# Expert weight streaming: a new home slot for each expert's first up-projection unit, and a reordered load sequence

A Trainium2 kernel in raw Bass, reviewed for correctness before it was run.

## The reference

~~~python
import math
import jax
import jax.numpy as jnp
from jax import lax
import numpy as np
D_MODEL = 1024
BATCH = 1
SEQ = 256
DEPTH = 2
GRID_W = 64
CTX_LEN = 256
HEADS_A = 4
HD_A = 64
VD_A = 2 * HD_A
WIDTH_A = HEADS_A * VD_A
HEADS_B = 4
KV_HEADS_B = 2
REP_B = HEADS_B // KV_HEADS_B
HD_B = 64
WIDTH_B = HEADS_B * HD_B
WINDOW = 128
BLOCK = 128
CONV_CH = 256
CONV_K = 31
MIX_WIDTH = WIDTH_A + WIDTH_B + CONV_CH
SEG_QA = HEADS_A * 2 * HD_A
SEG_KA = HEADS_A * 2 * HD_A
SEG_VA = HEADS_A * VD_A
SEG_QB = HEADS_B * HD_B
SEG_KB = KV_HEADS_B * HD_B
SEG_VB = KV_HEADS_B * HD_B
SEG_UC = 2 * CONV_CH
IN_WIDTH = SEG_QA + SEG_KA + SEG_VA + SEG_QB + SEG_KB + SEG_VB + SEG_UC
SPLIT_POINTS = (SEG_QA,
                SEG_QA + SEG_KA,
                SEG_QA + SEG_KA + SEG_VA,
                SEG_QA + SEG_KA + SEG_VA + SEG_QB,
                SEG_QA + SEG_KA + SEG_VA + SEG_QB + SEG_KB,
                SEG_QA + SEG_KA + SEG_VA + SEG_QB + SEG_KB + SEG_VB)
N_EXPERTS = 16
N_GROUPS = 4
EXPERTS_PER_GROUP = N_EXPERTS // N_GROUPS
TOP_K = 2
EXPERT_FF = 512
ROPE_BASE = 10000.0
EPS = 1e-6
NEG_INF = -1e30
kernel_name = 'hybrid_diffusion_parallel_heads_moe'
def rmsnorm(x, g):
    xf = x.astype(jnp.float32)
    y = xf * lax.rsqrt(jnp.mean(xf * xf, axis=-1, keepdims=True) + EPS)
    return (y * g.astype(jnp.float32)).astype(x.dtype)
def modulate(h, shift, scale):
    return h * (1 + scale) + shift
def axial_rope_tables(n_tok, head_dim):
    rows = n_tok // GRID_W
    row = jnp.repeat(jnp.arange(rows, dtype=jnp.float32), GRID_W)
    col = jnp.tile(jnp.arange(GRID_W, dtype=jnp.float32), rows)
    pos = jnp.stack([row, col], axis=-1)
    n_freq = head_dim // 4
    inv = ROPE_BASE ** (-jnp.arange(n_freq, dtype=jnp.float32) / n_freq)
    ang = pos[:, :, None] * inv[None, None, :]
    return jnp.cos(ang), jnp.sin(ang)
def apply_axial_rope(x, cos, sin):
    shp = x.shape
    nf = shp[-1] // 4
    xr = x.reshape(shp[:-1] + (2, 2, nf))
    x1 = xr[..., 0, :]
    x2 = xr[..., 1, :]
    bshape = (1, shp[1]) + (1,) * (x.ndim - 3) + (2, nf)
    c = cos.reshape(bshape).astype(x.dtype)
    s = sin.reshape(bshape).astype(x.dtype)
    out = jnp.stack([x1 * c - x2 * s, x2 * c + x1 * s], axis=-2)
    return out.reshape(shp)
def diff_softmax_attend(q, k, v, lam):
    s = jnp.einsum('bqhmd,bkhmd->bhmqk', q, k).astype(jnp.float32) * (HD_A ** -0.5)
    p = jax.nn.softmax(s, axis=-1)
    a = p[:, :, 0] - lam * p[:, :, 1]
    return jnp.einsum('bhqk,bkhe->bqhe', a.astype(v.dtype), v)
def diff_attention_latent(q, k_all, v_all, lam):
    B, S = q.shape[:2]
    nb = S // BLOCK
    qb = jnp.moveaxis(q.reshape((B, nb, BLOCK) + q.shape[2:]), 1, 0)
    ob = lax.map(lambda qi: diff_softmax_attend(qi, k_all, v_all, lam), qb)
    return jnp.moveaxis(ob, 0, 1).reshape(B, S, HEADS_A, VD_A)
def diff_head_norm(o, g, lambda_init):
    of = o.astype(jnp.float32)
    y = of * lax.rsqrt(jnp.mean(of * of, axis=-1, keepdims=True) + EPS) * g.astype(jnp.float32)
    y = y * (1.0 - lambda_init)
    return y.reshape(o.shape[:2] + (WIDTH_A,)).astype(o.dtype)
def sink_softmax(scores, sink):
    full = jnp.concatenate([scores, jnp.broadcast_to(sink, scores.shape[:-1] + (1,))], axis=-1)
    return jax.nn.softmax(full, axis=-1)[..., :-1]
def window_sink_gqa_latent(q, k, v, kc, vc, sink):
    B, S = q.shape[:2]
    C = kc.shape[1]
    nb = S // BLOCK
    scale = HD_B ** -0.5
    qb = q.reshape(B, nb, BLOCK, KV_HEADS_B, REP_B, HD_B)
    pad = ((0, 0), (BLOCK, BLOCK), (0, 0), (0, 0))
    kp = jnp.pad(k, pad).reshape(B, nb + 2, BLOCK, KV_HEADS_B, HD_B)
    vp = jnp.pad(v, pad).reshape(B, nb + 2, BLOCK, KV_HEADS_B, HD_B)
    kband = jnp.concatenate([kp[:, :-2], kp[:, 1:-1], kp[:, 2:]], axis=2)
    vband = jnp.concatenate([vp[:, :-2], vp[:, 1:-1], vp[:, 2:]], axis=2)
    s_loc = jnp.einsum('bnqgrd,bnkgd->bngrqk', qb, kband).astype(jnp.float32) * scale
    blk = jnp.arange(nb)[:, None]
    qpos = blk * BLOCK + jnp.arange(BLOCK)[None, :]
    kpos = (blk - 1) * BLOCK + jnp.arange(3 * BLOCK)[None, :]
    valid = (jnp.abs(qpos[:, :, None] - kpos[:, None, :]) <= WINDOW) & (kpos >= 0)[:, None, :] & (kpos < S)[:, None, :]
    s_loc = jnp.where(valid[None, :, None, None], s_loc, NEG_INF)
    s_ctx = jnp.einsum('bnqgrd,bkgd->bngrqk', qb, kc).astype(jnp.float32) * scale
    sk = sink.astype(jnp.float32).reshape(KV_HEADS_B, REP_B)[None, None, :, :, None, None]
    p = sink_softmax(jnp.concatenate([s_ctx, s_loc], axis=-1), sk)
    p_ctx = p[..., :C].astype(v.dtype)
    p_loc = p[..., C:].astype(v.dtype)
    o = jnp.einsum('bngrqk,bkgd->bnqgrd', p_ctx, vc) + jnp.einsum('bngrqk,bnkgd->bnqgrd', p_loc, vband)
    return o.reshape(B, S, WIDTH_B)
def sink_gqa_context(q, k, v, sink):
    B, C = q.shape[:2]
    qg = q.reshape(B, C, KV_HEADS_B, REP_B, HD_B)
    s = jnp.einsum('bqgrd,bkgd->bgrqk', qg, k).astype(jnp.float32) * (HD_B ** -0.5)
    sk = sink.astype(jnp.float32).reshape(KV_HEADS_B, REP_B)[None, :, :, None, None]
    p = sink_softmax(s, sk)
    o = jnp.einsum('bgrqk,bkgd->bqgrd', p.astype(v.dtype), v)
    return o.reshape(B, C, WIDTH_B)
def conv_module(u, w, b, ln_g, ln_b):
    a, g = jnp.split(u, 2, axis=-1)
    z = a * jax.nn.sigmoid(g)
    z = lax.conv_general_dilated(z, w[:, None, :], window_strides=(1,),
                                 padding=[(CONV_K // 2, CONV_K // 2)],
                                 dimension_numbers=('NWC', 'WIO', 'NWC'),
                                 feature_group_count=CONV_CH) + b
    zf = z.astype(jnp.float32)
    mu = jnp.mean(zf, axis=-1, keepdims=True)
    var = jnp.mean(jnp.square(zf - mu), axis=-1, keepdims=True)
    zn = (zf - mu) * lax.rsqrt(var + EPS) * ln_g.astype(jnp.float32) + ln_b.astype(jnp.float32)
    return jax.nn.silu(zn).astype(u.dtype)
def grouped_moe(h, router_w, router_bias, w1, w3, w2):
    n = h.shape[0]
    s = jax.nn.sigmoid((h @ router_w).astype(jnp.float32))
    biased = s + router_bias.astype(jnp.float32)
    grp = lax.top_k(biased.reshape(n, N_GROUPS, EXPERTS_PER_GROUP), TOP_K)[0].sum(-1)
    g_sel = jnp.argmax(grp, axis=-1)
    in_grp = (jnp.arange(N_EXPERTS) // EXPERTS_PER_GROUP)[None, :] == g_sel[:, None]
    _, idx = lax.top_k(jnp.where(in_grp, biased, -jnp.inf), TOP_K)
    sel = jnp.take_along_axis(s, idx, axis=-1)
    wts = sel / jnp.sum(sel, axis=-1, keepdims=True)
    combine = jnp.sum(jax.nn.one_hot(idx, N_EXPERTS, dtype=jnp.float32) * wts[..., None], axis=1).astype(h.dtype)
    out = jnp.zeros_like(h)
    for e in range(N_EXPERTS):
        he = (jax.nn.silu(h @ w1[e]) * (h @ w3[e])) @ w2[e]
        out = out + combine[:, e:e + 1] * he
    return out
def setup_inputs(seed: int = 0) -> dict:
    key = jax.random.key(seed)
    ks = jax.random.split(key, 24)
    D = D_MODEL
    def nrm(k, shape, s):
        return jax.random.normal(k, shape, jnp.float32) * s
    return {
        'x': nrm(ks[0], (BATCH, SEQ, D), 1.0),
        'c': nrm(ks[1], (BATCH, D), 1.0),
        'ctx': nrm(ks[2], (BATCH, CTX_LEN, D), 1.0),
        'c_ctx': nrm(ks[3], (D,), 1.0),
        'w_ada': nrm(ks[4], (DEPTH, D, 6 * D), 0.5 * D ** -0.5),
        'b_ada': nrm(ks[5], (DEPTH, 6 * D), 0.02),
        'g_mix': 1.0 + nrm(ks[6], (DEPTH, D), 0.05),
        'w_in': nrm(ks[7], (DEPTH, D, IN_WIDTH), D ** -0.5),
        'diff_lambda': nrm(ks[8], (DEPTH, 4, HD_A), 0.1),
        'diff_norm_g': 1.0 + nrm(ks[9], (DEPTH, VD_A), 0.05),
        'attn_sink': nrm(ks[10], (DEPTH, HEADS_B), 0.5),
        'conv_w': nrm(ks[11], (DEPTH, CONV_K, CONV_CH), CONV_K ** -0.5),
        'conv_b': nrm(ks[12], (DEPTH, CONV_CH), 0.02),
        'conv_ln_g': 1.0 + nrm(ks[13], (DEPTH, CONV_CH), 0.05),
        'conv_ln_b': nrm(ks[14], (DEPTH, CONV_CH), 0.02),
        'w_out': nrm(ks[15], (DEPTH, MIX_WIDTH, D), MIX_WIDTH ** -0.5),
        'g_ffn': 1.0 + nrm(ks[16], (DEPTH, D), 0.05),
        'router_w': nrm(ks[17], (D, N_EXPERTS), D ** -0.5),
        'router_bias': nrm(ks[18], (N_EXPERTS,), 0.01),
        'w1': nrm(ks[19], (DEPTH, N_EXPERTS, D, EXPERT_FF), D ** -0.5),
        'w3': nrm(ks[20], (DEPTH, N_EXPERTS, D, EXPERT_FF), D ** -0.5),
        'w2': nrm(ks[21], (DEPTH, N_EXPERTS, EXPERT_FF, D), EXPERT_FF ** -0.5),
        'g_final': 1.0 + nrm(ks[22], (D,), 0.05),
    }
def reference(x, c, ctx, c_ctx, w_ada, b_ada, g_mix, w_in, diff_lambda, diff_norm_g, attn_sink,
              conv_w, conv_b, conv_ln_g, conv_ln_b, w_out, g_ffn, router_w, router_bias, w1, w3, w2, g_final):
    B, S, D = x.shape
    C = ctx.shape[1]
    cos, sin = axial_rope_tables(S, HD_A)
    xc = ctx
    silu_c = jax.nn.silu(c)
    silu_cc = jax.nn.silu(c_ctx)
    for l in range(DEPTH):
        last = l == DEPTH - 1
        mod = (silu_c @ w_ada[l] + b_ada[l]).reshape(B, 6, D)
        modc = (silu_cc @ w_ada[l] + b_ada[l]).reshape(6, D)
        h = modulate(rmsnorm(x, g_mix[l]), mod[:, 0, None], mod[:, 1, None])
        hc = modulate(rmsnorm(xc, g_mix[l]), modc[0], modc[1])
        qa, ka, va, qb, kb, vb, uc = jnp.split(h @ w_in[l], SPLIT_POINTS, axis=-1)
        qa_c, ka_c, va_c, qb_c, kb_c, vb_c, uc_c = jnp.split(hc @ w_in[l], SPLIT_POINTS, axis=-1)
        qa = apply_axial_rope(qa.reshape(B, S, HEADS_A, 2, HD_A), cos, sin)
        ka = apply_axial_rope(ka.reshape(B, S, HEADS_A, 2, HD_A), cos, sin)
        va = va.reshape(B, S, HEADS_A, VD_A)
        ka_c = ka_c.reshape(B, C, HEADS_A, 2, HD_A)
        va_c = va_c.reshape(B, C, HEADS_A, VD_A)
        qb = apply_axial_rope(qb.reshape(B, S, HEADS_B, HD_B), cos, sin)
        kb = apply_axial_rope(kb.reshape(B, S, KV_HEADS_B, HD_B), cos, sin)
        vb = vb.reshape(B, S, KV_HEADS_B, HD_B)
        kb_c = kb_c.reshape(B, C, KV_HEADS_B, HD_B)
        vb_c = vb_c.reshape(B, C, KV_HEADS_B, HD_B)
        lambda_init = 0.8 - 0.6 * math.exp(-0.3 * l)
        dl = diff_lambda[l].astype(jnp.float32)
        lam = jnp.exp(jnp.sum(dl[0] * dl[1])) - jnp.exp(jnp.sum(dl[2] * dl[3])) + lambda_init
        k_all = jnp.concatenate([ka_c, ka], axis=1)
        v_all = jnp.concatenate([va_c, va], axis=1)
        o_a = diff_head_norm(diff_attention_latent(qa, k_all, v_all, lam), diff_norm_g[l], lambda_init)
        o_b = window_sink_gqa_latent(qb, kb, vb, kb_c, vb_c, attn_sink[l])
        o_c = conv_module(uc, conv_w[l], conv_b[l], conv_ln_g[l], conv_ln_b[l])
        x = x + mod[:, 2, None] * (jnp.concatenate([o_a, o_b, o_c], axis=-1) @ w_out[l])
        if not last:
            o_ac = diff_head_norm(diff_softmax_attend(qa_c.reshape(B, C, HEADS_A, 2, HD_A), ka_c, va_c, lam),
                                  diff_norm_g[l], lambda_init)
            o_bc = sink_gqa_context(qb_c.reshape(B, C, HEADS_B, HD_B), kb_c, vb_c, attn_sink[l])
            o_cc = conv_module(uc_c, conv_w[l], conv_b[l], conv_ln_g[l], conv_ln_b[l])
            xc = xc + modc[2] * (jnp.concatenate([o_ac, o_bc, o_cc], axis=-1) @ w_out[l])
        h2 = modulate(rmsnorm(x, g_ffn[l]), mod[:, 3, None], mod[:, 4, None])
        if last:
            tokens = h2.reshape(B * S, D)
        else:
            h2c = modulate(rmsnorm(xc, g_ffn[l]), modc[3], modc[4])
            tokens = jnp.concatenate([h2.reshape(B * S, D), h2c.reshape(B * C, D)], axis=0)
        y = grouped_moe(tokens, router_w, router_bias, w1[l], w3[l], w2[l])
        x = x + mod[:, 5, None] * y[:B * S].reshape(B, S, D)
        if not last:
            xc = xc + modc[5] * y[B * S:].reshape(B, C, D)
    return rmsnorm(x, g_final)
_drawn_inputs = setup_inputs
def setup_inputs(seed=0):
    import zlib
    import numpy as np
    out = dict(_drawn_inputs(seed))
    spreads = {}
    factors = {'diff_lambda': 2.881,
     'attn_sink': 25.563,
     'conv_b': 6.345,
     'conv_ln_g': 3.389,
     'conv_ln_b': 8.0,
     'diff_norm_g': 3.422}
    for name, (base, spread) in spreads.items():
        noise = np.random.default_rng([zlib.crc32(name.encode()), seed]).standard_normal(out[name].shape)
        drawn = base * np.exp(spread * noise) if base else spread * noise
        out[name] = jnp.asarray(drawn.astype(out[name].dtype))
    for name, factor in factors.items():
        out[name] = (out[name] * factor).astype(out[name].dtype)
    return out
~~~

## The kernel before

This version passed the check below.

Parts that the change does not touch are left out, as marked.

~~~python
import itertools
import math
from contextlib import ExitStack
import concourse.bass as bass
import numpy as np
from concourse import mybir
P = 128
D = 1024
KD = D // P
S_LAT = 256
S_CTX = 256
TOK = S_LAT + S_CTX
TILES = TOK // P
DEPTH = 2
GRID_W = 64
HD = 64
BLK_A, BLK_B = 4, 2
BLK = BLK_A + BLK_B
VW = 512 + 128
CH = 256
KCONV = 31
PADC = KCONV // 2
E_N, E_G, E_F = 16, 4, 512
SLOT = 32
SLOT_BITS = SLOT.bit_length() - 1
NG = P // SLOT
NW = D // NG
NCF = E_F // P
BMAX = 2 * TOK // SLOT + E_N
CB = BMAX + 4
PEEL = 4
ROWS_N = 23
EPS = 1e-6
BIG = 1e30
NO_ROW = 1 << 20
WINDOW = 128
CHUNK = 512
QUADS = 6 * D // CHUNK // 4
OUT_N = D // CHUNK
RING = 6
GROUPS = 3
EXTRA = 3 * GROUPS - RING
LATE = (1, 1)
C_ID, C_TRI, C_ONE = 0, 128, 256
C_ROPE = 384
C_MASK = C_ROPE + 2 * 128
C_I16 = C_MASK + 2 * 256
C_I4 = C_I16 + 16
C_TOK = C_I4 + 4
C_SLOT = C_TOK + TILES
C_COL = C_SLOT + P
C_LT = C_COL + CB
C_Q = C_LT + 16 + E_N
C_RW = C_Q + 1
C_RB = C_RW + KD * E_N
C_SINK = C_RB + E_N
C_W = C_SINK + DEPTH * 4
def routed(l):
    return TOK if l < DEPTH - 1 else S_LAT
def lambda_init(l):
# ... lines 61 to 105 left out
COLUMNS = ((0, 4, 1, 5, 2, 6, 3, 7), (0, 1, 2, 3))
SUMS_AFTER = {("va", 0): "mu", ("va", 2): "var"}
# ... lines 108 to 190 left out
                    put(("h2T", l, step[1], h))
            else:
                put(("rt", l, step[1]))
        put(("rk", l))
        put(("tb", l))
    return plan, uses
def ring_plan():
    uses, at, front, experts = [0] * (RING + EXTRA), 0, [], []
    for l in range(DEPTH):
        row = {}
        for name in front_units(l):
            row[name] = (at, uses[at])
            uses[at] += 1
            at = (at + 1) % RING
        front.append(row)
        groups = [[(at + 3 * g_ + w) % RING for w in range(3)] for g_ in range(2)] + [list(range(RING, RING + EXTRA))]
        experts.append((groups, list(uses)))
        for e in range(E_N):
            for x in groups[e % GROUPS]:
                uses[x] += 1
        at = (at + 3) % RING
    return front, experts
def in_jobs(l):
    q_tiles = TILES if l == 0 else 2
    return ([("uc", f) for f in (2, 3, 0, 1)] + [("ka", t) for t in range(TILES)] + [("b", t) for t in range(TILES)]
            + [("va", t) for t in range(TILES)] + [("qa", t) for t in range(q_tiles)])
def by_column(job):
    return job[0] in ("ka", "qa") and job[1] >= S_LAT // P
def is_staged(job):
    return job[0] in ("ka", "b", "qa") and not by_column(job)
def quad_after(l, job):
    last_of = {"uc": (0, 1), "ka": (0, 2)}
    last = {j[0]: j for j in in_jobs(l)}
    return last_of.get(job[0]) if l == 0 and last[job[0]] == job else None
def front_units(l):
    out = [("half", 0, j) for j in range(2)] if l == 0 else [("ada",) + (LATE[0], 4 * LATE[1] + j) for j in range(4)]
    for seg in ("uc", "ka", "b", "va", "qa"):
        if l == 0 and seg == "uc":
            out += [("half", 1, j) for j in range(2)]
        out.insert(0 if l and seg == "uc" else len(out), (seg,))
        job = [j for j in in_jobs(l) if j[0] == seg][-1]
# ... lines 232 to 241 left out
def t_jobs(l):
    return [(n, m) for n, (_, u) in enumerate(units_of(l)) for m in range(1 if u < BLK_A else 2)]
def attention_steps(l):
    units, tj = units_of(l), t_jobs(l)
# ... lines 246 to 250 left out
    def fill(count):
        nonlocal k
        while count and dense and (dense[0][0] == "A" or dense[0][1] in heads_out):
            out.append(dense[0] + (k,))
            k, count = k + 1, count - 1
# ... lines 256 to 259 left out
    for n in range(len(units)):
# ... lines 261 to 264 left out
        if n:
            fill(per_unit)
        out += [("T", x) for x, (a, _) in enumerate(tj) if a == n]
        out += [("O", x) for x, (a, _) in enumerate(tj) if a == n - 1]
        if l == 0 and n == 5:
# ... lines 270 to 288 left out
def hybrid_moe_kernel(nc, A):
    fp32, i32 = mybir.dt.float32, mybir.dt.int32
    ALU, ACT, AX = mybir.AluOpType, mybir.ActivationFunctionType, mybir.AxisListType
    PLAN, USES = bank_plan()
    ctx = ExitStack()
    with ctx:
        def sb(name, shape, dt=fp32):
            return ctx.enter_context(nc.sbuf_tensor(name, shape, dt))
        def sem(name):
            return ctx.enter_context(nc.semaphore(name))
# ... lines 299 to 301 left out
        HT = sb("HT", [P, KD, TOK])
        XG = sb("XG", [P, TILES + 2, D])
        X = XG[:, 0:TILES]
        gate = XG[:, TILES:TILES + 2]
        cst = sb("cst", [P, C_W])
        SC = sb("SC", [P, KD, 32])
        PC = sb("PC", [P, DEPTH, ROWS_N])
        NC = sb("NC", [P, DEPTH, 5])
        CW = sb("CW", [P, 2, DEPTH * KCONV])
# ... lines 311 to 316 left out
        AB = sb("AB", [P, DEPTH, 2, 2, KD])
        FA = sb("FA", [P, 2, 2, KD])
        RM = sb("RM", [P, 2, KD, E_N])
        LB = sb("LB", [P, 2, E_N])
# ... lines 321 to 333 left out
        AW = 2560 + 2 * 3072 + 1024 + 1144 + 1024 + 3840
# ... lines 335 to 343 left out
        V = cut(TILES * VW, 0).rearrange("p (t w) -> p t w", t=TILES)
        qT = cut(BLK * TOK).rearrange("p (b t) -> p b t", b=BLK)
        kT = cut(BLK * TOK).rearrange("p (b t) -> p b t", b=BLK)
        G = cut(2 * TOK).rearrange("p (c t) -> p c t", c=2)
        ZP_AT = at[0]
# ... lines 349 to 351 left out
        PB = cut(2048, S1).rearrange("p (b m k) -> p b m k", b=2, m=2)
        aT = cut(1024).rearrange("p (b k) -> p b k", b=2)
        WM = [piece[:, 0:KD * 2 * E_N].rearrange("p (k c e) -> p k c e", k=KD, c=2) for piece in (area[:, at[0]:at[0] + KD * 2 * E_N], acc[:, 0])]
        O = [cut(BLK * P), area[:, ZP_AT:ZP_AT + BLK * P]]
        RT = cut(1024, S1).rearrange("p (b k) -> p b k", b=2)
        ST = cut(1024).rearrange("p (b k) -> p b k", b=2)
# ... lines 358 to 363 left out
        YS = cut(TILES * D, 0).rearrange("p (t d) -> p t d", t=TILES)
        bias0 = cut(512)
        CR = cut(128)
        CRS = cut(128)
        ROWS_AT = at[0]
        PR = cut(128)
        CWR = cut(256)
        DL = cut(DEPTH * 4 * HD).rearrange("p (l a d) -> p l a d", l=DEPTH, a=4)
# ... lines 372 to 374 left out
        DLP = cut(DEPTH * 2 * HD).rearrange("p (l a d) -> p l a d", l=DEPTH, a=2)
# ... lines 376 to 378 left out
        HTR_AT = at[0]
        hTr = cut(2 * KD * P).rearrange("p (b k t) -> p b k t", b=2, k=KD)
        R_AT = at[0]
        RW = TILES * E_N
        e_s, e_b, e_t = (cut(RW).rearrange("p (t e) -> p t e", e=E_N) for _ in range(3))
        OH = cut(2 * RW).rearrange("p (k t e) -> p k t e", k=2, e=E_N)
        oh = [OH[:, k] for k in range(2)]
        e_2 = cut(2 * RW).rearrange("p (k t e) -> p k t e", k=2, e=E_N)
        MM = cut(RW).rearrange("p (t e) -> p t e", e=E_N)
        PM = cut((TILES + 1) * E_N).rearrange("p (t e) -> p t e", e=E_N)
# ... lines 389 to 400 left out
        PAY = cut(2 * TILES * 2).rearrange("p (k t w) -> p k t w", k=2, w=2)
# ... lines 402 to 406 left out
        TG = cut(CB).bitcast(i32)
        TS = cut(CB).bitcast(i32)
        TW = cut(CB)
# ... lines 410 to 413 left out
        YM_AT = at[0]
# ... lines 415 to 419 left out
        EX_AT = max(at[0], 2816)
        PO = cut(2 * TILES * P, 0).rearrange("p (a s) -> p a s", s=P)
        CO = cut(2 * TILES * CB).rearrange("p (a c) -> p a c", c=CB)
        RH = cut(2 * TILES * 2 * CB).rearrange("p (a w c) -> p a w c", w=2, c=CB)
        assert at[0] <= EX_AT
        UNIT = KD * CHUNK
# ... lines 426 to 428 left out
        YB = [area[:, c:c + D] for c in (3 * D // 2, 5 * D // 2, 7 * D // 2, HTR_AT + D)]
        assert EX_AT >= 2 * D and U7_AT >= 9 * D // 2
        YA = cut(TILES * D, U7_AT).rearrange("p (t d) -> p t d", t=TILES)
        GFIN = area[:, AW - NW - D:AW - NW]
        G4 = area[:, AW - NW:AW]
        SQ = [area[:, c:c + D] for c in range(HTR_AT, HTR_AT + TILES * D, D)]
        SQ[1] = YA[:, 1]
        assert YM_AT <= AW - NW - D
        ps = ctx.enter_context(nc.psum_tensor("ps", [P, 8, CHUNK], fp32))
        B_W13, B_W2 = 2, 3
        modD = nc.dram_tensor("mod_rows", [DEPTH, 2, 6 * D], fp32).ap()
        h2D = [nc.dram_tensor(f"h2_rows_{l}", [routed(l), D], fp32).ap() for l in range(DEPTH)]
        yD = [nc.dram_tensor(f"expert_rows_{l}", [2 * routed(l), D], fp32).ap() for l in range(DEPTH)]
# ... lines 442 to 512 left out
        sidx_set = sems("scatter_rows_set", DEPTH)
        sp_passed = sem("sp_waits_passed")
        pe_passed = sem("pe_waits_passed")
        pool_passed = sem("pool_waits_passed")
# ... lines 517 to 535 left out
        def barrier(e, n):
            e.drain().then_inc(phase, 1)
            e.wait_ge(phase, 4 * n)
        def hold(e, semaphore, value, passed):
            e.wait_ge(semaphore, value)
            e.sem_inc(passed, 1)
# ... lines 542 to 546 left out
        MODS = [(l, q) for l in range(DEPTH) for q in range(QUADS)]
        def bias_of(n):
            return bias0 if n == 0 else bias12[:, n % 2] if n < QUADS else G[:, 1, 0:CHUNK] if MODS[n] != LATE else bias12[:, 0]
        IN_COL = {"qa": 0, "ka": 1, "va": 2, "b": 3, "uc": 4}
        FRONT, EXPERTS = ring_plan()
        extra = [HT[:].rearrange("p k t -> p (k t)"), area[:, U7_AT:U7_AT + UNIT]]
        def unit_of_slot(x):
            return ring[:, x] if x < RING else extra[x - RING].rearrange("p (k n) -> p k n", k=KD)
        def is_spare(l, e, turn, w):
            return isinstance(turn, int) and (e, w) == (GROUPS, 0)
        def spare_of(l):
            if l == DEPTH - 1:
                return [XG[:, 2:TILES + 2].rearrange("p t d -> p (t d)").rearrange("p (k n) -> p k n", k=KD)]
            return [piece.rearrange("p (k n) -> p k n", k=KD // 2) for piece in (gate.rearrange("p c d -> p (c d)"), area[:, AW - UNIT // 2:AW])]
        def unit_of_ada(x):
            return ring[:, x].rearrange("p k n -> p (k n)").rearrange("p (k n) -> p k n", k=2)
        def w2_of_slot(x):
            if pieces(x) == 2:
                halves = area[:, EX_AT:EX_AT + 2 * piece_step].rearrange("p (a n) -> p a n", a=2)[:, :, 0:UNIT // 2]
            else:
                halves = unit_of_slot(x).rearrange("p (a k) n -> p a (k n)", a=2)
            return halves.rearrange("p a (k n) -> p a k n", k=2)
        def slot(l, n):
            return FRONT[l][n][0]
        def use(l, n):
            return FRONT[l][n][1]
        def arrived(e, l, n):
            e.wait_ge(ring_full[slot(l, n)], 16 * (use(l, n) + 1))
        def expert_slots(l, e):
            return EXPERTS[l][0][e % GROUPS]
        def expert_uses(l, e, x, turn=0):
            return EXPERTS[l][1][x] + e // GROUPS + turn
        def pieces(x):
            return 2 if x == RING + EXTRA - 1 else 1
        def landed(l, e, x, turn=0):
            return 16 * pieces(x) * (expert_uses(l, e, x, turn) + 1)
        def ffn_gain(l):
            return acc.rearrange("p c t -> p (c t)") if l == 0 else gate[:, 1]
        def ffn_rows(l, cnd):
            if l:
                return X[:, 2:4]
            rows = ring[:, EXPERTS[l][0][1][0]].rearrange("p k n -> p (k n)")
            return rows[:, cnd * 2 * D:(cnd + 1) * 2 * D].rearrange("p (v d) -> p v d", v=2)
        out_v = A["out"].rearrange("b (t p) d -> p (b t) d", p=P)
        w_ada_v = A["w_ada"].rearrange("l (k p) n -> l p k n", p=P)
        w_in_v = A["w_in"].rearrange("l (k p) n -> l p k n", p=P)
        w_out_v = A["w_out"].rearrange("l (k p) n -> l p k n", p=P)
        w2_v = A["w2"].rearrange("l e (p k) n -> l e p k n", p=P)
        block = ctx.enter_context(nc.Block())
        @block.sync
        def _(sp):
            def load(l, n, src):
                if use(l, n):
                    sp.wait_ge(ring_free[slot(l, n)], use(l, n))
                dst = unit_of_ada(slot(l, n)) if n[0] == "ada" else ring[:, slot(l, n)]
                sp.dma_start(dst, src).then_inc(ring_full[slot(l, n)], 16)
            sp.dma_start(X[:, 0:2], A["x"].rearrange("b (t p) d -> p (b t) d", p=P)).then_inc(x_in, 16)
            sp.dma_start(X[:, 2:4], A["ctx"].rearrange("b (t p) d -> p (b t) d", p=P)).then_inc(x_in, 16)
            for l in range(DEPTH):
                names = front_units(l)
                if l == 0:
                    names.insert(2, names.pop(names.index(("uc",))))
                for name in names:
                    if l and name == ("ada", LATE[0], 4 * LATE[1] + 2):
                        sp.wait_ge(y_in[1], 16 * l)
                    if name[0] == "half":
                        h, w = name[1:]
                        src = w_ada_v[0, :, :, w * D + h * CHUNK:w * D + (h + 1) * CHUNK]
                    elif name[0] == "ada":
                        q, j = divmod(name[2], 4)
                        src = w_ada_v[name[1], :, 2 * j:2 * j + 2, q * 4 * CHUNK:(q + 1) * 4 * CHUNK]
                    elif name[0] == "out":
                        src = w_out_v[l, :, :, name[1] * CHUNK:(name[1] + 1) * CHUNK]
                    else:
                        src = w_in_v[l, :, :, IN_COL[name[0]] * CHUNK:(IN_COL[name[0]] + 1) * CHUNK]
                    load(l, name, src)
                    if l == 0 and name == ("half", 1, 1):
                        sp.dma_start(rows_in[:, late_rows], A["rows"][:, late_rows]).then_inc(par2_in, 16)
                        sp.dma_start(cst[:, late_cst], A["cst"][:, late_cst]).then_inc(cst2_in, 16)
                def load_expert(e, turn, at_e, which=(0, 1, 2)):
                    peeled, last = isinstance(turn, int), l == DEPTH - 1
                    for w in which:
                        x = expert_slots(l, e)[w]
                        if peeled and e == 1 and w == 0 and l == 0:
                            sp.wait_ge(h2_done[l], routed(l) // P)
                        if peeled and e == 2 and w == 0:
                            sp.wait_ge(x_add[l], routed(l) // P)
                            if last:
                                for j in range(NG):
                                    c0 = 5 * D + j * NW
                                    sp.dma_start(G4[SLOT * j:SLOT * (j + 1)], modD[l, 0:1, c0:c0 + NW].broadcast_to([SLOT, NW])).then_inc(gate2_in, 16)
                                sp.dma_start(GFIN, A["g_final"].rearrange("(a n) -> a n", a=1).broadcast_to([P, D])).then_inc(fin_g, 16)
                        if peeled and e == 2 and w == (2 if last else 1):
                            sp.wait_ge(pl_done, l + 1)
                            sp.wait_ge(h2_out[l], 16 * (routed(l) // P))
                            sp.wait_ge(gath[l][0], 16)
                        n = expert_uses(l, e, x, turn)
                        if not (peeled and e < 2):
                            ey, wy = (e - 1, w + 1) if w < 2 else (e, 0)
                            if peeled and last:
                                ey, wy = {(2, 2): (2, 1), (3, 0): (2, 0), (3, 1): (3, 0), (3, 2): (2, 2)}.get((e, w), (ey, wy))
                            y = expert_slots(l, ey)[wy]
                            hold(sp, ring_full[y], landed(l, ey, y, turn), sp_passed)
                        if is_spare(l, e, turn, w):
                            sp.wait_ge(h2_done[l] if last else x_add[l], routed(l) // P)
                        elif not isinstance(n, int) or n > 0:
                            hold(sp, ring_free[x], n, sp_passed)
                        src = A["w13"][l, bass.ds(at_e, 1), w].squeeze(0) if w < 2 else w2_v[l, bass.ds(at_e, 1)].squeeze(0)
                        if is_spare(l, e, turn, w) and not last:
                            for a, signal in enumerate((spare_in, ring_full[x])):
                                sp.dma_start(spare_of(l)[a], src[:, KD // 2 * a:KD // 2 * (a + 1)]).then_inc(signal, 16)
                        elif w < 2:
                            sp.dma_start(spare_of(l)[0] if is_spare(l, e, turn, w) else unit_of_slot(x), src).then_inc(ring_full[x], 16)
                        elif pieces(x) == 1:
                            sp.dma_start(unit_of_slot(x).rearrange("p k n -> p (k n)"), src.rearrange("p k n -> p (k n)")).then_inc(ring_full[x], 16)
                        else:
                            for a in range(2):
                                sp.dma_start(w2_of_slot(x)[:, a], src[:, 2 * a:2 * a + 2]).then_inc(ring_full[x], 16)
                for e in range(GROUPS - 1):
                    load_expert(e, 0, e)
                if l == 0:
                    load_expert(2, 0, 2)
                    load_expert(3, 0, 3)
                else:
                    load_expert(2, 0, 2, (0, 1))
                    load_expert(3, 0, 3, (0,))
                    load_expert(2, 0, 2, (2,))
                    load_expert(3, 0, 3, (1, 2))
                with sp.Fori(1, (E_N - 1) // GROUPS) as i:
                    for q in range(GROUPS):
                        load_expert(1 + q, i, 3 * i + 1 + q)
                for cnd in range(2 if l == 0 else 0):
                    sp.dma_start(gate[:, cnd], modD[l, cnd:cnd + 1, 5 * D:6 * D].broadcast_to([P, D])).then_inc(gate2_in, 16)
            sp.wait_ge(fin_o, 3)
            sp.dma_start(out_v[:, 1, 0:D // 2], X[:, 1, 0:D // 2]).then_inc(stored, 16)
        @block.gpsimd
        def _(pool):
            g = nc.gpsimd
            chain = [0]
            def link(ins):
                chain[0] += 1
                ins.then_inc(pool_chain, 1)
                pool.wait_ge(pool_chain, chain[0])
            g.memset(half[:], -0.5)
            g.memset(SC[:], 0.0)
            pool.drain().then_inc(setup, 1)
            def rsqrt(out, s_, m_, n):
                link(g.tensor_scalar(m_, s_, 1.0 / n, EPS, ALU.mult, ALU.add))
                return g.tensor_tensor(out, m_, half[:].to_broadcast(list(out.shape)), ALU.pow)
# ... lines 696 to 698 left out
            def load_bias(n):
                l_, q = MODS[n]
                if n == 0:
                    for h in range(2):
                        for w in range(2):
                            for c in range(4):
                                col = w * D + h * CHUNK + c * P
                                pool.dma_start(bias0[32 * c:32 * c + 32, h * NW + w * P:h * NW + (w + 1) * P],
                                               A["b_ada"][0:1, col:col + P].broadcast_to([32, P])).then_inc(bias_in[0], 16)
                    return
                for j in range(4):
                    col = (4 * q + j) * CHUNK
                    pool.dma_start(bias_of(n)[32 * j:32 * j + 32, :],
                                   A["b_ada"][l_:l_ + 1, col:col + CHUNK].broadcast_to([32, CHUNK])).then_inc(bias_in[n % 3], 16)
            def store_mod(n):
                l_, q = MODS[n]
                for j in range(4):
                    col = (4 * q + j) * CHUNK
                    pool.dma_start(modD[l_, :, col:col + CHUNK], mst_of(MODS[n])[32 * j:32 * j + 2, :]).then_inc(mod_out[MODS[n]], 16)
            def load_ffn_rows(l):
                if l == 0:
                    x = EXPERTS[l][0][1][0]
                    pool.wait_ge(ring_free[x], EXPERTS[l][1][x])
                for cnd in range(2 if l == 0 else 1):
                    for v in range(2):
                        pool.dma_start(ffn_rows(l, cnd)[:, v], modD[l, cnd:cnd + 1, (3 + v) * D:(4 + v) * D].broadcast_to([P, D])).then_inc(bc_in[l], 16)
                pool.dma_start(ffn_gain(l), A["g_ffn"][l:l + 1, :].broadcast_to([P, D])).then_inc(bc_in[l], 16)
            for l in range(DEPTH):
                nq = TILES if l == 0 else 2
# ... lines 728 to 752 left out
                for cnd in range(conds):
                    pool.dma_start(gate[:, cnd], modD[l, cnd:cnd + 1, 2 * D:3 * D].broadcast_to([P, D])).then_inc(gate_in[l], 16)
                if l:
                    n = MODS.index((1, 2))
# ... lines 757 to 769 left out
                link(g.memset(xg[:], 0.0))
                pool.wait_ge(pl_done, l + 1)
                pool.wait_ge(h2_out[l], 16 * nq)
                h2_rows = h2D[l].rearrange("t (q n) -> (t q) n", q=NG)
                y_rows = yD[l].rearrange("t (q n) -> (t q) n", q=NG)
                def gather(n, r, made_=0):
# ... lines 776 to 780 left out
                    else:
                        g.tensor_copy(at_, TG[:, bass.ds(n, 1)]).then_inc(gidx_set[l], 1)
                        hold(pool, gidx_set[l], made_ + 1, pool_passed)
                    pool.indirect_dma_start(xg[:, r * NW:(r + 1) * NW], None, h2_rows, bass.IndirectOffsetOnAxis(ap=at_, axis=0),
                                            bounds_check=routed(l) * NG - 1, oob_is_err=False).then_inc(gath[l][r], 16)
                def scatter(m, r):
                    if not isinstance(m, int):
                        hold(pool, scat[l][r], pool.snap(sent) * 8, pool_passed)
                    g.tensor_copy(sidx[r], TS[:, bass.ds(m, 1)]).then_inc(sidx_set[l], 1)
                    hold(pool, sidx_set[l], m + 1, pool_passed)
                    hold(pool, y_rdy[l], m + 2, pool_passed)
                    pool.indirect_dma_start(y_rows, bass.IndirectOffsetOnAxis(ap=sidx[r], axis=0), ym[:, r * NW:(r + 1) * NW], None,
                                            bounds_check=2 * routed(l) * NG - 1, oob_is_err=False).then_inc(scat[l][r], 16)
                for n in range(PEEL):
                    gather(n, n % 2)
# ... lines 796 to 822 left out
        def _(act):
# ... lines 824 to 833 left out
            for l in range(DEPTH):
# ... lines 835 to 965 left out
                def second(i):
                    act.wait_ge(x_add[l], i + 1)
                    s.activation(H2[:, i], X[:, i], ACT.Square, accum_out=ss[:, i:i + 1]).then_inc(ss2[l], 1)
                for st_ in attention_steps(l):
# ... lines 970 to 979 left out
                def store_h2(i):
                    act.wait_ge(h2_done[l], i + 1)
                    act.dma_start(h2D[l].rearrange("(t p) d -> t p d", p=P)[i], H2[:, i]).then_inc(h2_out[l], 16)
                def columns(i):
                    if i >= 2:
# ... lines 985 to 1009 left out
                hold(act, scat[l][1], odd, act_passed)
                act.wait_ge(ring_free[RING + 1], expert_uses(l, E_N - 2, RING + 1) + 1)
                for i in range(2):
                    act.dma_start(YA[:, i], y_v[:, i, 0]).then_inc(ya_in[i], 16)
# ... lines 1014 to 1029 left out
        def _(dve):
# ... lines 1031 to 1100 left out
            def combine_first(l, i):
                if i == 0 and l == 0:
                    dve.wait_ge(gate2_in, 32)
                dve.wait_ge(ya_in[i], 16 * (l + 1))
                if l == 0:
# ... lines 1106 to 1131 left out
            for l in range(DEPTH):
# ... lines 1133 to 1340 left out
                def add_half(i, h):
# ... lines 1342 to 1350 left out
                    if h == OUT_N - 1:
                        dve.drain().then_inc(x_add[l], 1)
                def take_dense(step):
                    if step[0] == "A":
# ... lines 1355 to 1388 left out
                def make_h2(i):
# ... lines 1390 to 1392 left out
                    dve.drain()
                    v.tensor_tensor(H2[:, i], hn[:, i % 2], ffn_rows(l, cnd)[:, 0], ALU.add).then_inc(h2_done[l], 1)
                for i in range(nq - 2):
                    make_h2(i)
# ... lines 1397 to 1413 left out
                def over(x_, n):
                    return x_[:, 0:nq].unsqueeze(2).to_broadcast([P, nq, n])
                def consts(c0, n):
                    return cst[:, c0:c0 + n].unsqueeze(1).to_broadcast([P, nq, n])
                dve.wait_ge(sig_done[l], 1)
# ... lines 1419 to 1538 left out
                v.tensor_scalar(TG[:], TS[:], NG * NO_ROW + NG * routed(l) - 1, None, ALU.bitwise_and)
                dve.drain().then_inc(pl_done, 1)
                dve.drain().then_inc(nb_ready, 1)
                dve.sem_inc(y_rdy[l], 1)
# ... lines 1543 to 1547 left out
                def copy_x(n):
                    if isinstance(n, int):
                        dve.wait_ge(gath[l][n % 2], 16 * (n // 2) + 16)
                        at_ = n % 2 * NW
                    else:
# ... lines 1553 to 1557 left out
                def copy_y(m):
# ... lines 1559 to 1566 left out
                    if l == 0:
                        v.tensor_copy(dst, ps[:, B_W2, 0:NW]).then_inc(y_rdy[l], 1)
                    else:
                        v.tensor_tensor(dst, ps[:, B_W2, 0:NW], G4, ALU.mult).then_inc(y_rdy[l], 1)
                def step(b):
                    turn_x(b + 1)
                    hold(dve, si_rdy[l], b + 1, dve_passed)
                    v.scalar_tensor_tensor(gg, sg, TW[:, bass.ds(b, 1)], ps[:, B_W13, P:2 * P], ALU.mult, ALU.mult).then_inc(g_rdy[l], 1)
                    if not isinstance(b, int) or b:
                        copy_y(b - 1)
# ... lines 1577 to 1579 left out
                if l:
                    dve.wait_ge(gate2_in, 32 + 16 * NG)
                copy_x(0)
                turn_x(0)
# ... lines 1584 to 1601 left out
                if l == DEPTH - 1:
                    dve.wait_ge(fin_g, 16)
                    for i in range(2):
                        dve.wait_ge(rs_done, TILES * DEPTH + i + 1)
                        for half in (slice(0, D // 2), slice(D // 2, D)):
                            v.scalar_tensor_tensor(X[:, i, half], X[:, i, half], rstd[:, i:i + 1], GFIN[:, half], ALU.mult, ALU.mult).then_inc(fin_o, 1)
                if l == DEPTH - 1:
                    barrier(dve, bar(l, 6))
        @block.tensor
        def _(pe):
# ... lines 1612 to 1648 left out
            def ada_part(l, q, k):
# ... lines 1650 to 1658 left out
                if k == KD - 1:
                    made(last, key)
                    pe.drain().then_inc(ring_free[x], 1)
                elif k % 2:
                    last.then_inc(ring_free[x], 1)
            def ada(l, q):
                for k in range(KD):
                    ada_part(l, q, k)
            def ada_half(h):
                key = ("ada", 0, 0, h)
                claim(pe, key)
                for w in range(2):
# ... lines 1671 to 1675 left out
                    if w == 0:
                        last.then_inc(ring_free[x], 1)
                made(last, key)
                pe.drain().then_inc(ring_free[x], 1)
            def half_columns(h):
                key = ("modc", 0, h)
# ... lines 1682 to 1686 left out
            for l in range(DEPTH):
# ... lines 1688 to 1757 left out
                for x_, job in enumerate(jobs):
# ... lines 1759 to 1761 left out
                    if l == 0 and seg == "uc":
                        conv_part(x_, KD // 2)
                        if x_ < 3:
                            continue
                        pe.drain().then_inc(ring_free[slot(l, (seg,))], 1)
                        conv_weights()
                        pe.wait_ge(cst2_in, 16)
# ... lines 1769 to 1791 left out
                    if x_ == len(jobs) - 1 or jobs[x_ + 1][0] != seg:
                        pe.drain().then_inc(ring_free[slot(l, (seg,))], 1)
                    if l and job == jobs[3]:
                        for k in range(KD - 4, KD):
# ... lines 1796 to 1880 left out
                def columns(i):
                    pe.wait_ge(x_add[l], i + 1)
                    for h in range(2):
                        key = ("h2T", l, i, h)
# ... lines 1885 to 1897 left out
                for st_ in route_steps(l):
                    if st_[0] == "W":
                        for k in range(KD):
                            out_part(*st_[1:], k)
                        pe.drain().then_inc(ring_free[slot(l, ("out", st_[2]))], 1)
                    elif st_[0] == "T":
                        columns(st_[1])
# ... lines 1905 to 1923 left out
                pe.reg_mov(done, 0)
                def w2_product(b, sl, until=None, free=()):
                    pe.wait_ge(gt_rdy[l], b)
                    pe.wait_ge(y_rdy[l], b)
                    if until is not None:
                        pe.wait_ge(ring_full[sl], until)
                    w = w2_of_slot(sl)
                    for k in range(NCF):
                        lhsT = gT[:, k * SLOT:(k + 1) * SLOT]
                        for j in range(NG):
                            last = mm(ps[SLOT * j:SLOT * (j + 1), B_W2, 0:NW], lhsT, w[:, k // 2, k % 2, j * NW:(j + 1) * NW], k == 0, k == NCF - 1)
                            if k * NG + j < len(free):
                                last.then_inc(ring_free[free[k * NG + j]], 1)
                    last.then_inc(w2_full[l], 1)
                def step(slots, prev_slot, waits, free=(), first=False, up=None, release=None):
                    b = pe.snap(done)
                    if not first:
                        hold(pe, g_rdy[l], b, pe_passed)
                    pe.wait_ge(xt_rdy[l], b + 1)
                    if waits:
                        for q in range(2):
                            pe.wait_ge(ring_full[slots[q]], waits[q])
                    half = NG // 2
                    up = up or [[unit_of_slot(x)] for x in slots[:2]]
                    for k in range(KD):
                        lhsT = xT[:, k * SLOT:(k + 1) * SLOT]
                        for j in range(NG):
                            last = mm(ps[SLOT * j:SLOT * (j + 1), B_W13, 0:NW], lhsT,
                                      up[j // half][k * len(up[j // half]) // KD][:, k % (KD // len(up[j // half])), j % half * NW:(j % half + 1) * NW],
                                      k == 0, k == KD - 1)
                            if k * NG + j < len(free):
                                last.then_inc(ring_free[free[k * NG + j]], 1)
                    last.then_inc(w13_full[l], 1)
                    if not first:
                        w2_product(b, prev_slot, waits[2] if waits else None)
                        if release is not None:
                            pe.drain().then_inc(ring_free[release], 1)
                    pe.reg_add(done, done, 1)
                def expert(e, turn, at_e, first=False):
                    sl, before = expert_slots(l, e), expert_slots(l, e - 1)
                    waits = [landed(l, e, x, turn) for x in sl[:2]]
                    free, release = [], None
                    if not first:
                        waits.append(landed(l, e - 1, before[2], turn))
                        free = [before[0], before[1]]
                        if l == DEPTH - 1 or isinstance(turn, int) and e < GROUPS:
                            release = before[2]
                        elif not isinstance(turn, int):
                            free.append(expert_slots(l, e - 2)[2])
                    else:
                        waits.append(None)
                    blocks = pe.value_load(nb[0:1, bass.ds(at_e, 1)], min_val=1, max_val=TOK // SLOT)
                    up = [spare_of(l) if is_spare(l, e, turn, w) else [unit_of_slot(sl[w])] for w in range(2)]
                    if l == 0 and is_spare(l, e, turn, 0):
                        pe.wait_ge(spare_in, 16)
                    step(sl, before[2], waits, free, first, up, release)
                    with pe.If(blocks > 1):
                        hold(pe, ring_full[sl[2]], landed(l, e, sl[2], turn), pe_passed)
                        with pe.Fori(1, blocks):
                            step(sl, sl[2], None, up=up)
                expert(0, 0, 0, True)
                for e in range(1, GROUPS + 1):
                    expert(e, 0, e)
                with pe.Fori(1, (E_N - 1) // GROUPS) as i:
                    for q in range(GROUPS):
                        expert(1 + q, i, 3 * i + 1 + q)
                b = pe.snap(done)
                last_e = E_N - 1
                sl = expert_slots(l, last_e)
                w2_product(b, sl[2], landed(l, last_e, sl[2]), [sl[0], sl[1]] + ([] if l == DEPTH - 1 else [expert_slots(l, last_e - 1)[2]]))
                pe.drain().then_inc(ring_free[sl[2]], 1)
                barrier(pe, bar(l, 5))
                if l == DEPTH - 1:
                    barrier(pe, bar(l, 6))
_NAMES = ["x", "c", "ctx", "c_ctx", "w_ada", "b_ada", "w_in", "w_out", "g_ffn", "w2", "g_final"]
def kernel(**inputs):
# ... lines 2000 to 2003 left out
    for name in _NAMES:
        a = np.ascontiguousarray(inputs[name])
        arrays[f"in_{name}"] = a
        A[name] = nc.dram_tensor(f"in_{name}", a.shape, mybir.dt.from_np(a.dtype), kind="ExternalInput").ap()
    arrays["in_w13"] = up_weights(inputs)
    A["w13"] = nc.dram_tensor("in_w13", arrays["in_w13"].shape, mybir.dt.float32, kind="ExternalInput").ap()
    arrays["in_cst"] = constants(inputs)
    arrays["in_rows"] = parameter_rows(inputs)
    A["rows"] = nc.dram_tensor("in_rows", arrays["in_rows"].shape, mybir.dt.float32, kind="ExternalInput").ap()
    A["cst"] = nc.dram_tensor("in_cst", arrays["in_cst"].shape, mybir.dt.float32, kind="ExternalInput").ap()
    A["out"] = nc.dram_tensor("out", (1, S_LAT, D), mybir.dt.float32, kind="ExternalOutput").ap()
# ... lines 2015 to 2017 left out
~~~

## The change

Expert 3's first unit lies in spare memory, so the slot that expert 0's first unit leaves stays empty until expert 6. The change books expert 3's first unit on expert 2's slot semaphores and moves every later first unit one group back, so expert 4 can take expert 0's slot as soon as it is free. In its loop the sync engine then loads each expert's first unit ahead of the previous expert's `w2`, and every load in the loop still follows one particular earlier load's landing. `first_home`, `first_of` and `expert_uses` keep the slot choice and the use counts equal on the loading and the consuming side.

~~~diff
--- before.py
+++ after.py
@@ -205,12 +205,14 @@
         front.append(row)
         groups = [[(at + 3 * g_ + w) % RING for w in range(3)] for g_ in range(2)] + [list(range(RING, RING + EXTRA))]
         experts.append((groups, list(uses)))
         for e in range(E_N):
-            for x in groups[e % GROUPS]:
+            for x in [groups[first_home(e)][0]] + groups[e % GROUPS][1:]:
                 uses[x] += 1
         at = (at + 3) % RING
     return front, experts
+def first_home(e):
+    return e if e < GROUPS else (e - 1) % GROUPS
 def in_jobs(l):
     q_tiles = TILES if l == 0 else 2
     return ([("uc", f) for f in (2, 3, 0, 1)] + [("ka", t) for t in range(TILES)] + [("b", t) for t in range(TILES)]
             + [("va", t) for t in range(TILES)] + [("qa", t) for t in range(q_tiles)])
@@ -571,11 +573,16 @@
         def use(l, n):
             return FRONT[l][n][1]
         def arrived(e, l, n):
             e.wait_ge(ring_full[slot(l, n)], 16 * (use(l, n) + 1))
-        def expert_slots(l, e):
-            return EXPERTS[l][0][e % GROUPS]
+        def first_of(e, turn):
+            return first_home(e) if isinstance(turn, int) else (e - 1) % GROUPS
+        def expert_slots(l, e, turn=0):
+            groups = EXPERTS[l][0]
+            return [groups[first_of(e, turn)][0]] + groups[e % GROUPS][1:]
         def expert_uses(l, e, x, turn=0):
+            if x in [g_[0] for g_ in EXPERTS[l][0]] and not (isinstance(turn, int) and e < GROUPS):
+                return EXPERTS[l][1][x] + (e - 1) // GROUPS + turn + (1 if first_of(e, turn) == GROUPS - 1 else 0)
             return EXPERTS[l][1][x] + e // GROUPS + turn
         def pieces(x):
             return 2 if x == RING + EXTRA - 1 else 1
         def landed(l, e, x, turn=0):
@@ -622,60 +629,63 @@
                     load(l, name, src)
                     if l == 0 and name == ("half", 1, 1):
                         sp.dma_start(rows_in[:, late_rows], A["rows"][:, late_rows]).then_inc(par2_in, 16)
                         sp.dma_start(cst[:, late_cst], A["cst"][:, late_cst]).then_inc(cst2_in, 16)
-                def load_expert(e, turn, at_e, which=(0, 1, 2)):
-                    peeled, last = isinstance(turn, int), l == DEPTH - 1
-                    for w in which:
-                        x = expert_slots(l, e)[w]
-                        if peeled and e == 1 and w == 0 and l == 0:
-                            sp.wait_ge(h2_done[l], routed(l) // P)
-                        if peeled and e == 2 and w == 0:
-                            sp.wait_ge(x_add[l], routed(l) // P)
-                            if last:
-                                for j in range(NG):
-                                    c0 = 5 * D + j * NW
-                                    sp.dma_start(G4[SLOT * j:SLOT * (j + 1)], modD[l, 0:1, c0:c0 + NW].broadcast_to([SLOT, NW])).then_inc(gate2_in, 16)
-                                sp.dma_start(GFIN, A["g_final"].rearrange("(a n) -> a n", a=1).broadcast_to([P, D])).then_inc(fin_g, 16)
-                        if peeled and e == 2 and w == (2 if last else 1):
-                            sp.wait_ge(pl_done, l + 1)
-                            sp.wait_ge(h2_out[l], 16 * (routed(l) // P))
-                            sp.wait_ge(gath[l][0], 16)
-                        n = expert_uses(l, e, x, turn)
-                        if not (peeled and e < 2):
-                            ey, wy = (e - 1, w + 1) if w < 2 else (e, 0)
-                            if peeled and last:
-                                ey, wy = {(2, 2): (2, 1), (3, 0): (2, 0), (3, 1): (3, 0), (3, 2): (2, 2)}.get((e, w), (ey, wy))
-                            y = expert_slots(l, ey)[wy]
-                            hold(sp, ring_full[y], landed(l, ey, y, turn), sp_passed)
-                        if is_spare(l, e, turn, w):
-                            sp.wait_ge(h2_done[l] if last else x_add[l], routed(l) // P)
-                        elif not isinstance(n, int) or n > 0:
-                            hold(sp, ring_free[x], n, sp_passed)
-                        src = A["w13"][l, bass.ds(at_e, 1), w].squeeze(0) if w < 2 else w2_v[l, bass.ds(at_e, 1)].squeeze(0)
-                        if is_spare(l, e, turn, w) and not last:
-                            for a, signal in enumerate((spare_in, ring_full[x])):
-                                sp.dma_start(spare_of(l)[a], src[:, KD // 2 * a:KD // 2 * (a + 1)]).then_inc(signal, 16)
-                        elif w < 2:
-                            sp.dma_start(spare_of(l)[0] if is_spare(l, e, turn, w) else unit_of_slot(x), src).then_inc(ring_full[x], 16)
-                        elif pieces(x) == 1:
-                            sp.dma_start(unit_of_slot(x).rearrange("p k n -> p (k n)"), src.rearrange("p k n -> p (k n)")).then_inc(ring_full[x], 16)
-                        else:
-                            for a in range(2):
-                                sp.dma_start(w2_of_slot(x)[:, a], src[:, 2 * a:2 * a + 2]).then_inc(ring_full[x], 16)
+                last = l == DEPTH - 1
+                def behind(e, w, turn):
+                    y = expert_slots(l, e, turn)[w]
+                    hold(sp, ring_full[y], landed(l, e, y, turn), sp_passed)
+                def load_unit(e, w, turn, at_e, after=None):
+                    x = expert_slots(l, e, turn)[w]
+                    if isinstance(turn, int) and (e, w) == (1, 0) and l == 0:
+                        sp.wait_ge(h2_done[l], routed(l) // P)
+                    if isinstance(turn, int) and (e, w) == (2, 0):
+                        sp.wait_ge(x_add[l], routed(l) // P)
+                        if last:
+                            for j in range(NG):
+                                c0 = 5 * D + j * NW
+                                sp.dma_start(G4[SLOT * j:SLOT * (j + 1)], modD[l, 0:1, c0:c0 + NW].broadcast_to([SLOT, NW])).then_inc(gate2_in, 16)
+                            sp.dma_start(GFIN, A["g_final"].rearrange("(a n) -> a n", a=1).broadcast_to([P, D])).then_inc(fin_g, 16)
+                    if isinstance(turn, int) and (e, w) == (2, 2 if last else 1):
+                        sp.wait_ge(pl_done, l + 1)
+                        sp.wait_ge(h2_out[l], 16 * (routed(l) // P))
+                        sp.wait_ge(gath[l][0], 16)
+                    if after:
+                        behind(*after)
+                    n = expert_uses(l, e, x, turn)
+                    if is_spare(l, e, turn, w):
+                        sp.wait_ge(h2_done[l] if last else x_add[l], routed(l) // P)
+                    elif not isinstance(n, int) or n > 0:
+                        hold(sp, ring_free[x], n, sp_passed)
+                    src = A["w13"][l, bass.ds(at_e, 1), w].squeeze(0) if w < 2 else w2_v[l, bass.ds(at_e, 1)].squeeze(0)
+                    if is_spare(l, e, turn, w) and not last:
+                        for a, signal in enumerate((spare_in, ring_full[x])):
+                            sp.dma_start(spare_of(l)[a], src[:, KD // 2 * a:KD // 2 * (a + 1)]).then_inc(signal, 16)
+                    elif w < 2:
+                        sp.dma_start(spare_of(l)[0] if is_spare(l, e, turn, w) else unit_of_slot(x), src).then_inc(ring_full[x], 16)
+                    elif pieces(x) == 1:
+                        sp.dma_start(unit_of_slot(x).rearrange("p k n -> p (k n)"), src.rearrange("p k n -> p (k n)")).then_inc(ring_full[x], 16)
+                    else:
+                        for a in range(2):
+                            sp.dma_start(w2_of_slot(x)[:, a], src[:, 2 * a:2 * a + 2]).then_inc(ring_full[x], 16)
                 for e in range(GROUPS - 1):
-                    load_expert(e, 0, e)
-                if l == 0:
-                    load_expert(2, 0, 2)
-                    load_expert(3, 0, 3)
+                    for w in range(3):
+                        load_unit(e, w, 0, e)
+                load_unit(2, 0, 0, 2, (1, 1, 0))
+                load_unit(2, 1, 0, 2, (1, 2, 0))
+                if last:
+                    load_unit(3, 0, 0, 3, (2, 0, 0))
+                    load_unit(2, 2, 0, 2, (2, 1, 0))
                 else:
-                    load_expert(2, 0, 2, (0, 1))
-                    load_expert(3, 0, 3, (0,))
-                    load_expert(2, 0, 2, (2,))
-                    load_expert(3, 0, 3, (1, 2))
+                    load_unit(2, 2, 0, 2, (2, 0, 0))
+                    load_unit(3, 0, 0, 3, (2, 1, 0))
+                load_unit(3, 1, 0, 3, (3, 0, 0))
                 with sp.Fori(1, (E_N - 1) // GROUPS) as i:
                     for q in range(GROUPS):
-                        load_expert(1 + q, i, 3 * i + 1 + q)
+                        load_unit(1 + q, 0, i, 3 * i + 1 + q, (q - 1, 2, i))
+                        load_unit(q, 2, i, 3 * i + q, (q, 1, i))
+                        load_unit(1 + q, 1, i, 3 * i + 1 + q, (1 + q, 0, i))
+                load_unit(E_N - 1, 2, 0, E_N - 1, (E_N - 1, 1, 0))
                 for cnd in range(2 if l == 0 else 0):
                     sp.dma_start(gate[:, cnd], modD[l, cnd:cnd + 1, 5 * D:6 * D].broadcast_to([P, D])).then_inc(gate2_in, 16)
             sp.wait_ge(fin_o, 3)
             sp.dma_start(out_v[:, 1, 0:D // 2], X[:, 1, 0:D // 2]).then_inc(stored, 16)
@@ -1959,9 +1969,9 @@
                         if release is not None:
                             pe.drain().then_inc(ring_free[release], 1)
                     pe.reg_add(done, done, 1)
                 def expert(e, turn, at_e, first=False):
-                    sl, before = expert_slots(l, e), expert_slots(l, e - 1)
+                    sl, before = expert_slots(l, e, turn), expert_slots(l, e - 1, turn)
                     waits = [landed(l, e, x, turn) for x in sl[:2]]
                     free, release = [], None
                     if not first:
                         waits.append(landed(l, e - 1, before[2], turn))
~~~

## The check

The check is the build for the chip, then a run in the instruction-level simulator with its race detector on. The run must end, and the outputs must be finite and agree with the reference within bounds. The ways it can end:

A. it passes
B. a data race: two accesses to the same memory (SBUF, PSUM or DRAM) that nothing orders, a PSUM bank conflict among them
C. a semaphore race: a wait that different increments can meet, or an increment or clear that is not ordered with a wait and can change what the wait sees
D. deadlock or hang: instructions wait on each other for ever, whether the build finds the cycle, the simulator stops, or the run times out
E. NaN or inf turns up in an output or on the way
F. wrong values: finite, but they differ from the reference by more than the check allows
G. a read of memory that was never written or still holds another tile's data, or an access out of bounds
H. the build refuses the kernel: no space, an operand or instruction that the hardware rules do not allow, or a check of the builder such as low-precision accumulation
I. the chip stops the program with an error

## The review, before the run

**Slot and use arithmetic.** Write g0, g1 and g2 = [6, 7, 8] for the groups, with counts relative to the layer's base.
- First-unit slots serve g0[0]: experts 0, 4, 7, 10, 13. g1[0]: 1, 5, 8, 11, 14. Slot 6: 2, 3, 6, 9, 12, 15.
- `expert_uses` gives expert 4 (e=1, i=1) 0+1+0 = 1 and expert 5 gives 1. Expert 6 gives 0+1+1 = 2, and peeled expert 3 gives 0+0+1 = 1. Expert 15 in the loop (e=3, i=4) gives 5. All match.
- `ring_plan` counts with `first_home`, so layer 1 starts from 5, 5 and 6. PE releases the same numbers.
- Second and third units keep `e // GROUPS + turn`. The load after the loop, (15, 2), gives 5, as before.

**Index -1.** `(q - 1, 2, i)` at q=0 asks for e=-1. `expert_slots` takes `groups[-1 % 3][2]`, slot 8. `landed` is 32·(base−1+i+1), which is expert 2's landing at i=1. The first-slot entry would be wrong for i=1, but only index 2 is read. Layer 0 forms `-1 + i` on a register; the kernel already lowers `b - 1`.

**Semaphore shared by experts 2 and 3 (least trusted).** Expert 3's spare load skips `ring_free` but signals `ring_full[6]`, as expert 2's load does. The Trainium skill's DMA page warns that two transfers in flight on one semaphore can satisfy a wait early.
- Layer 1: `load_unit(3, 0, 0, 3, (2, 0, 0))` waits for expert 2's landing first.
- Layer 0: `load_unit(2, 2, 0, 2, (2, 0, 0))` has already waited for it.
- So only expert 2's increments can meet PE's first threshold. Expert 3 then waits for 16·2 above the base. The old pairing of experts 0 and 3 on one semaphore had no such wait and passed.
- In layer 0 the first half signals `spare_in`, which PE also waits for.

**Reuse in flight.**
- Expert 4 overwrites g0[0] after `ring_free` = base+1, which is attached to a matmul of expert 1. PE matmuls complete in order, so expert 0's reads are over.
- Expert 6 overwrites slot 6 at base+2. Expert 4's step supplies the second increment, because `before = expert_slots(l, 0, turn)` yields slot 6.
- Layer 0 reloads `gate`, half of the spare, after the loop. SP has by then waited for slot 6 at base+2 or more, so expert 3's reads, extra blocks included, are done.
- Slot 6 is `HT`, now used by expert 15 instead of 14. PE waits for its landing, consumes it, then drains and reaches `barrier(pe, bar(l, 5))` before the next layer.
- ACT's `ring_free[RING + 1]` wait concerns slot 7, whose last user is still expert 14.

**Deadlock.** The steady order is (e-2,0), (e-3,2), (e-2,1), (e-1,0), (e-2,2), (e-1,1), (e,0).
- (e,0) needs e-3's first unit freed at e-2's step. That needs (e-2,0) and (e-2,1), and possibly (e-3,2) for extra blocks. All were issued earlier.
- (e-1,2) needs e-4's `w2`. Layer 0 frees it at e-2's step; layer 1 frees it one step sooner. Its inputs are already issued.
- Start: (3,2) needs expert 0's `w2`, released in expert 1's step. (5,2) needs expert 2's, freed in layer 0 by expert 4 through `free.append(expert_slots(l, e - 2)[2])`.
- End: (15,2) follows the loop and needs expert 12's `w2`, freed by expert 14 at the latest. Layer 1's `uc` takes g1[0], freed by expert 15's step, whose inputs are all issued.

**Preconditions.** The `h2_done`, `x_add`, `pl_done`, `h2_out` and `gath` waits stay before the same units, so the aliased rows, tables and `HT` keep their guards.

**Values and bounds.** `up[0]` and `up[1]` follow `sl[:2]`, and the spare view is still chosen only for peeled (3, 0). `3 * i + q` reaches 14. No shapes, dtypes or numerics change.

Chances: A 88%, B 3%, C 3%, D 2%, E 0.5%, F 1.5%, G 0.5%, H 1%, I 0.5%.

Forecast: A

## The result

The version passed the check. It also gave the right result on a Trainium2 chip.

## Which parts matter

Each of these was run through the same check:

- the change without its part at lines 209 to 209 (from `for x in groups[e % GROUPS]:`) of the kernel before: deadlocked ("DeadlockException: Deadlock detected! / simulate(): machine quiescent with 52 timeline(s) still parked — deadlock: /   core 0 I-1642: parked on SemWait { wait: SyncWait { sync_type: semaphore, id: 101, ant_name: Some("bank_full_1"), wait_mode: sem_ge_imm, wait_value: Some(22), wait_reg: None }, receive_overhead_ns: 8 }")
- the change without its part at lines 626 to 677 (from `def load_expert(e, turn, at_e, which=(0, 1, 2)):`) of the kernel before: deadlocked ("DeadlockException: Deadlock detected! / simulate(): machine quiescent with 6 timeline(s) still parked — deadlock: /   core 0 I-1599: parked on SemWait { wait: SyncWait { sync_type: semaphore, id: 214, ant_name: Some("w13_product_0"), wait_mode: sem_ge_reg, wait_value: None, wait_reg: Some("Activation_tmp_1596") }, receive_overhead_ns: 8 }")

## Why

**The slots and the counts move together.** By `first_home`, the first units of experts 0, 4, 7, 10 and 13 lie in `groups[0][0]`. Those of 1, 5, 8, 11 and 14 lie in `groups[1][0]`. Those of 2, 3, 6, 9, 12 and 15 are booked on slot 6. SP and PE both take the slot from `expert_slots(l, e, turn)` and the threshold from `expert_uses`, so a load and its matmul name the same semaphore and number. For expert 4 (`e` = 1, `i` = 1) that is `groups[0][0]` at base + 0 + 1 + 0 = base + 1. For expert 6 it is slot 6 at base + 0 + 1 + 1 = base + 2.

**The run with the old loader shows what a split gives.** The old `load_expert` calls `expert_slots(l, e)` without the trip. Its loop then puts `e` = 1 in `groups[1][0]`, and `e` = 2 and 3 in slot 6, so that loop never loads `groups[0][0]`. In code order, PE's `expert(1, i, ...)` on the first trip waits on `ring_full` of `groups[0][0]` for a second landing. SP runs on through other slots and never signals it. PE thus never makes expert 4's up-product. ACT, parked on "w13_product_0" with a register value, fits that. The line that names this semaphore is left out; `w13_full[l]` is the product count shown.

**The next layer starts from the right base.** `ring_plan` now counts `[groups[first_home(e)][0]] + groups[e % GROUPS][1:]`, which gives 5, 5 and 6 uses for the three first-unit slots. The old line gives 6, 5 and 5. In layer 1, SP's front `load` for old `groups[0][0]` would then wait for one release more than layer 0's experts make. PE's next release of that slot comes only after the unit that SP is holding back. That run did deadlock. Its one printed line, a wait on "bank_full_1" for 22, does not identify the waiting engine, so this chain is the likely reading and not a shown one.

**Two landings on slot 6's semaphore.** Expert 3's load into spare memory skips `ring_free` but signals `ring_full[6]`, as expert 2's load does. The two never overlap. In layer 1, `load_unit(3, 0, 0, 3, (2, 0, 0))` waits for expert 2's landing first. In layer 0, `load_unit(2, 2, 0, 2, (2, 0, 0))` has already done so. PE's thresholds are 16·(base + 1) and 16·(base + 2). Had expert 3's load been issued before that wait, its early increments could have met the first threshold; not run.

**Reuse.** Expert 4 overwrites expert 0's unit at `ring_free` = base + 1, attached to a matmul of expert 1's step. Expert 6 needs base + 2 on slot 6. The first increment comes in expert 3's step. The second comes in expert 4's step, where `expert_slots(l, e - 1, turn)` with `e` = 1 gives `(0 - 1) % 3` = 2, which is slot 6. Without `turn` there, PE would release `groups[0][0]` instead; not run.

**The negative index.** `(q - 1, 2, i)` at `q` = 0 asks for expert −1. Entry 2 is `groups[-1 % 3][2]`, slot 8, with −1 + i uses past the base: expert 2's `w2` on the first trip. Its first entry, `groups[1][0]`, would be wrong on the first trip, but nothing reads it.

**Order of loads.** From expert 6 on, expert e's first unit waits for e−3's release in e−2's step; experts 4 and 5 wait for the releases of experts 0 and 1 in the steps of experts 1 and 2. The loads that step needs all precede it in SP's order. The last `w2` follows the loop as `load_unit(E_N - 1, 2, 0, ...)`.

**Not settled.** No run isolates the new load order from the new slot choice. None removes `first_of` or PE's `turn` alone, and none shows a gain in time.

## On a chip

A simulator pass does not by itself show that no wait was met early by a second DMA in flight on the same semaphore; the Trainium skill's "DMA: Bandwidth & Descriptors" says the engines of one DMA finish independently and that such early passes were seen on trn2. Here the code keeps the two slot 6 loads apart with a `hold`, and the chip run gave the right result; nothing shown says how closely the simulator models partial increments.

## The review in hindsight

The forecast was right. Three steps decided it. The first is the slot-by-slot count ending "layer 1 starts from 5, 5 and 6", which covers one of the two parts whose removal deadlocked. The second is the check of `expert_uses` against the slot lists, ending "All match"; the old loader, which calls `expert_slots` without the trip, breaks that match. The third is the finding that "Expert 4's step supplies the second increment", with the call that yields slot 6 named.

One weak spot: "The old pairing of experts 0 and 3 on one semaphore had no such wait and passed" leans on an earlier pass and proves no ordering. The case did not need it, since the `behind` wait on expert 2's landing had already closed the point. "PE releases the same numbers" is also asserted in one line, with only the first-unit releases that experts 4 and 6 wait for counted out.

## What to carry to other kernels

When a buffer's home depends on the loop trip, check that the loader, the consumer, the release and the next phase's base count all give each use the same home; leaving either the old loader, which omits the trip, or the old base count in place deadlocked here. Tabulate uses per slot over all trips, peeled ones included, and compare them with the planner's totals. Where two loads signal one semaphore and a wait counts only the first, find the wait that keeps the second from starting before the first has landed.
